# A change to a kernel

A Trainium2 kernel in raw Bass. Each change is traced through the code before it is run; then its result is given, and at the end why.

## The inputs

From the reference program:

~~~python
D_MODEL = 1024
BATCH = 1
SEQ = 128
DEPTH = 2
DEC_BATCH = 1
DEC_SEQ = 256
PAST_LEN = 128
GRID_W = 64
HA = 4
DHA = 64
A_W = HA * 2 * DHA
POOL_WINDOWS = (2, 4, 8, 16)
POOL_G = 4
POOL_GC = 128
POOL_W = POOL_G * POOL_GC
HC = 8
KVC = 2
REPC = HC // KVC
DHC = 64
WINDOW = 128
C_W = HC * DHC
N_BRANCH = 3
BRANCH_W = 512
QBLK = 128
SPLITS = (A_W, A_W, A_W, POOL_W, C_W, KVC * DHC, KVC * DHC)
IN_W = sum(SPLITS)
ROPE_BASE = 10000.0
ROT_HALF = 32
D_FF = 2816
N_EXP = 8
TOP_K = 2
D_FF_E = 1408
N_DENSE = (DEPTH + 1) // 2
N_MOE = DEPTH // 2
EPS = 1e-6
NEG_INF = -1e30
kernel_name = "hybrid_diffusion_prefix_step"
F32 = jnp.float32
_drawn_inputs = setup_inputs
def setup_inputs(seed: int = 0) -> dict:
    key = jax.random.key(seed)
    ks = iter(jax.random.split(key, 40))
    def nrm(shape, scale=1.0):
        return jax.random.normal(next(ks), shape, F32) * scale
    def gain(shape):
        return 1.0 + nrm(shape, 0.05)
    D = D_MODEL
    return {
        "x_prompt": nrm((BATCH, SEQ, D)),
        "x_sample": nrm((DEC_BATCH, DEC_SEQ, D)),
        "cache_diff_k": nrm((DEC_BATCH, DEPTH, PAST_LEN, HA, 2, DHA)),
        "cache_diff_v": nrm((DEC_BATCH, DEPTH, PAST_LEN, HA, 2 * DHA)),
        "cache_win_k": nrm((DEC_BATCH, DEPTH, PAST_LEN, KVC, DHC)),
        "cache_win_v": nrm((DEC_BATCH, DEPTH, PAST_LEN, KVC, DHC)),
        "c": nrm((DEC_BATCH, D)),
        "c_ctx": nrm((D,)),
        "w_ada": nrm((DEPTH, D, 6 * D), 0.5 * D ** -0.5),
        "b_ada": nrm((DEPTH, 6 * D), 0.01),
        "norm1_g": gain((DEPTH, D)),
        "norm2_g": gain((DEPTH, D)),
        "w_in": nrm((DEPTH, D, IN_W), D ** -0.5),
        "w_gate": nrm((DEPTH, D, N_BRANCH * D), D ** -0.5),
        "lam_p": nrm((DEPTH, 4, DHA), 0.1),
        "subln_g": gain((DEPTH, 2 * DHA)),
        "w_pool": nrm((DEPTH, POOL_G, POOL_GC, POOL_GC), POOL_GC ** -0.5),
        "pool_scale": gain((DEPTH, POOL_W)),
        "sink": nrm((DEPTH, HC), 0.5),
        "w_branch": nrm((DEPTH, N_BRANCH, BRANCH_W, D), BRANCH_W ** -0.5),
        "w_out": nrm((DEPTH, D, D), D ** -0.5),
        "w_ff_gate": nrm((N_DENSE, D, D_FF), D ** -0.5),
        "w_ff_up": nrm((N_DENSE, D, D_FF), D ** -0.5),
        "w_ff_down": nrm((N_DENSE, D_FF, D), D_FF ** -0.5),
        "w_router": nrm((N_MOE, D, N_EXP), D ** -0.5),
        "w_ex_gate": nrm((N_MOE, N_EXP, D, D_FF_E), D ** -0.5),
        "w_ex_up": nrm((N_MOE, N_EXP, D, D_FF_E), D ** -0.5),
        "w_ex_down": nrm((N_MOE, N_EXP, D_FF_E, D), D_FF_E ** -0.5),
        "final_g": gain((D,)),
    }
def setup_inputs(seed=0):
    import zlib
    import numpy as np
    out = dict(_drawn_inputs(seed))
    spreads = {}
    factors = {'cache_win_k': 3.122,
     'cache_win_v': 3.073,
     'b_ada': 2.898,
     'subln_g': 4.454,
     'pool_scale': 4.079,
     'sink': 22.681,
     'norm2_g': 2.674}
    for name, (base, spread) in spreads.items():
        noise = np.random.default_rng([zlib.crc32(name.encode()), seed]).standard_normal(out[name].shape)
        drawn = base * np.exp(spread * noise) if base else spread * noise
        out[name] = __import__('jax').numpy.asarray(drawn.astype(out[name].dtype))
    for name, factor in factors.items():
        out[name] = (out[name] * factor).astype(out[name].dtype)
    return out
~~~

## The kernel

This version passes the check below. Parts that the changes do not touch are left out, as marked.

~~~python
import math
from contextlib import ExitStack
import numpy as np
import concourse.bass as bass
from concourse import mybir
F32 = mybir.dt.float32
F32R = mybir.dt.float32r
ALU = mybir.AluOpType
ACT = mybir.ActivationFunctionType
X = mybir.AxisListType.X
P = 128
D = 1024
KD = D // P
DEPTH = 2
BLK = 3
T = BLK * P
GRID_W = 64
HA, DHA = 4, 64
HC, KVC, DHC = 8, 2, 64
# ... lines 20 to 29 left out
N_EXP = 8
N_HALF = D_FF // F_U
MAX_TASKS = N_EXP + (2 * T - 1) // (P + 1)
RING = 3
SLOT = 16 * P
# ... lines 35 to 40 left out
MRAW = 6
# ... lines 42 to 49 left out
ADA_SLOTS = (8, 4, 8, 7, 6, 6)
ADA_FROM = (0, 8, 12, 26, 36, 42, 20, 33)
GAP1, GAP2 = 6, 7
GAP_SLOTS = {GAP1: 6, GAP2: 3}
# ... lines 54 to 65 left out
SQS = (0, 1, 1 + N_HALF, 2 + N_HALF)
SQ0 = (0, BLK, BLK + 5 * N_HALF, BLK + 5 + 5 * N_HALF)
# ... lines 68 to 74 left out
SH1, SC1, G1, SH2, SC2, G2 = (8 * i for i in range(6))
def shape_constants():
    ident = np.eye(P, dtype=np.float32)
# ... lines 78 to 103 left out
    before = (q[:, None] < q[None, :]).astype(np.float32)
# ... lines 105 to 108 left out
C_MASK, C_ROPE, C_TRI, C_POOL = 128, 384, 512, 576
POOL_COLS = 4 * (T + 2 * P)
C_SLOT = C_POOL + POOL_COLS
SLOT_COLS = 2 * P + BLK
def prefix_step_kernel(nc, a, outs, const):
    y_prompt, y_sample, new_dk, new_dv, new_wk, new_wv = outs
    ctx = ExitStack()
    with ctx:
        top = [(nc.sbuf_base + 31) // 32 * 32]
        sb_end = nc.sbuf_base + nc.sbuf_bytes_remaining
        def at(name, cols, offset, dt=F32, shape=None):
            return nc.alloc_sbuf_tensor_at(name, [P] + list(shape or [cols]), dt, offset=offset)
        def place(name, shape, dt=F32):
            n = int(np.prod(shape)) * 4
            t = nc.alloc_sbuf_tensor_at(name, [P] + list(shape), dt, offset=top[0])
            top[0] += (n + 31) // 32 * 32
            return t
        def sem(name):
            return ctx.enter_context(nc.semaphore(name))
# ... lines 128 to 131 left out
        xT_at = top[0]
        xT = place("xT", [KD, T])
        hhi_at = top[0]
        hhi = place("hhi", [KD, T], F32R)
        hlo_at = top[0]
        hlo = place("hlo", [KD, T], F32R)
        scratch_at = top[0]
        macc = place("macc", [KD, T])
        gbuf_at = top[0]
        gbuf = place("gbuf", [4, T])
        oraw_at = top[0]
        oraw = place("oraw", [4, T])
        ohi_at = top[0]
        ohi = place("ohi", [4, T], F32R)
        olo_at = top[0]
        olo = place("olo", [4, T], F32R)
        rcol = place("rcol", [2, BLK])
        cst = place("cst", [C_POOL])
        ones = place("ones", [P])
        epsc = place("epsc", [1])
        wpool = place("wpool", [4, P])
        wrout = place("wrout", [KD, 32])
        selz = place("selz", [7 * N_EXP])
# ... lines 155 to 160 stand in the diff
        amul = place("amul", [DEPTH, 2, KD, 2])
        subg = place("subg", [DEPTH])
        sinkr = place("sinkr", [DEPTH, HC])
        lamp = place("lamp", [DEPTH, 2])
# ... lines 165 to 168 left out
        posx = place("posx", [BLK, N_EXP])
# ... lines 170 to 176 left out
        shared = top[0]
# ... lines 178 to 207 left out
        hidlo = at("hidlo", KF * T, shared + KF * T * 4, F32R, [KF, T])
        sil = at("sil", 2 * T, shared + 2 * KF * T * 4, shape=[2, T])
        val = at("val", 2 * T, shared + 2 * KF * T * 4 + 3072, shape=[2, T])
# ... lines 211 to 217 stand in the diff
        xgl = at("xgl", D, moe_at + 4 * D, F32R, [KD, P])
        xrow = at("xrow", D, moe_at + 8 * D)
        ymax = at("ymax", BLK * D, xT_at, shape=[BLK, D])
        ymin = at("ymin", BLK * D, scratch_at, shape=[BLK, D])
        esil = at("esil", 512, oraw_at)
        lrow = at("lrow", T, oraw_at)
# ... lines 224 to 229 stand in the diff
        owner = at("owner", NQ * N_EXP, gbuf_at + 1536, shape=[NQ, N_EXP])
        by_task = at("by_task", BLK * NQ * N_EXP, gbuf_at + 1536 + 4 * NQ * N_EXP, shape=[BLK, NQ, N_EXP])
        slotc_at = gbuf_at + 1536 + 4 * (BLK + 1) * NQ * N_EXP
        slotc = at("slotc", SLOT_COLS, slotc_at)
# ... lines 234 to 239 left out
        ssum = at("ssum", 2 * T, olo_at + 3072, shape=[2, T])
# ... lines 241 to 245 left out
        ident = cst[:, 0:P]
# ... lines 247 to 249 left out
        ps = ctx.enter_context(nc.psum_tensor("ps", [P, 8, 512], F32))
# ... lines 251 to 260 left out
        res_done, half_done, down_m = sem("res_done"), sem("half_done"), sem("down_m")
        rstd_ready, rms_bc = sem("rstd_ready"), sem("rms_bc")
        init_in, ones_set = sem("init_in"), sem("ones_set")
        x_tr, x_ev, v_tr, v_ev = sem("x_tr"), sem("x_ev"), sem("v_tr"), sem("v_ev")
        sil_zeroed, silc_ready, pick_ready = sem("sil_zeroed"), sem("silc_ready"), sem("pick_ready")
        sqs_done, mod_done = sem("sqs_done"), sem("mod_done")
        sq_done, ssq_done, xn_done, hf_done = sem("sq_done"), sem("ssq_done"), sem("xn_done"), sem("hf_done")
# ... lines 268 to 271 left out
        layer_in = [sem(f"layer_in{l}") for l in range(DEPTH)]
# ... lines 273 to 282 left out
        merge_top = sem("merge_top")
# ... lines 284 to 290 stand in the diff
        xr_in, xg_tr, xgh_done, xg_ready = sem("xr_in"), sem("xg_tr"), sem("xgh_done"), sem("xg_ready")
        token_part = sem("token_part")
        half_rows, half_high = sem("half_rows"), sem("half_high")
# ... lines 294 to 300 left out
        sil_done, hid_done, unit_done = sem("sil_done"), sem("hid_done"), sem("unit_done")
# ... lines 302 to 307 stand in the diff
        lam_done, lam_sums, chain_p = sem("lam_done"), sem("lam_sums"), sem("chain_p")
        rt_sub, rt_exp, wrout_in = sem("rt_sub"), sem("rt_exp"), sem("wrout_in")
# ... lines 310 to 377 left out
        def _(sp):
# ... lines 379 to 496 left out
            last = sp.value_load(tasks[0:1, NQ:NQ + 1], min_val=N_EXP - 1, max_val=MAX_TASKS - 1)
# ... lines 498 to 512 left out
        def _(pool):
# ... lines 514 to 533 left out
            pool.wait_ge(sil_zeroed, 2)
            pool.dma_start(wrout[:, :, 0:N_EXP], a["w_router"][0].rearrange("(k p) e -> p k e", p=P)).then_inc(wrout_in, 16)
            pool.wait_ge(res_done, 8)
            for half in range(2):
                pool.dma_start(yd.rearrange("(t p) d -> p t d", p=P)[:, :, 512 * half:512 * half + 512],
                               cst[:, 0:512].unsqueeze(1).to_broadcast([P, MAX_TASKS, 512])).then_inc(yd_out, 16)
            pool.wait_ge(unit_done, 8 + 8 * N_HALF)
            pool.wait_ge(gap_done, sum(GAP_SLOTS.values()))
# ... lines 542 to 551 stand in the diff
                               ).then_inc(rows_in, 16)
            pool.dma_start(rows[:, 2, :], a["final_g"].rearrange("(o d) -> o d", o=1).to_broadcast([P, D])
                           ).then_inc(rows_in, 16)
            def gather(n, col):
                pool.indirect_dma_start(xrow[:, :], None, h2d, bass.IndirectOffsetOnAxis(ap=idxi[:, col:col + 1], axis=0)
                                        ).then_inc(xr_in, 16)
            def store(q):
# ... lines 559 to 565 stand in the diff
            with pool.Fori(0, last) as q:
# ... lines 567 to 572 left out
            pool.wait_ge(yd_out, last * 16 + 32)
# ... lines 574 to 581 left out
        def _(pe):
# ... lines 583 to 588 left out
            def ada_product(phase, i):
                n, last, bank = ada_slot(phase, i), ADA_SLOTS[phase] - 1, 7
                if phase == 0:
                    i, last = i % 2, 1
# ... lines 593 to 599 left out
            def gap_product(phase, i):
                last = GAP_SLOTS[phase] - 1
# ... lines 602 to 626 left out
            def mean_squares(i):
                parts = [ssum[:, 0, :], macc[:, 6, :], macc[:, 7, :]]
                if i == 2:
                    parts[1:1] = [ssum[:, 1, :], macc[:, 4, :], macc[:, 5, :]]
                for n, part in enumerate(parts):
                    left = len(parts) - n
                    if n == 0:
                        pe.wait_ge(sqs_done, SQS[i])
                    elif left <= 4:
                        pe.wait_ge(sq_done, SQ0[i] + (3 if left > 2 else 6 - left))
                    for b in range(BLK):
                        t = slice(b * P, (b + 1) * P)
                        mm = pe.matmul(ps[:, sum_bank(i) + b, 0:1], part[:, t], ones[:, 0:1], start=(n == 0), stop=(left == 1))
                mm.then_inc(ssq_done, 1)
# ... lines 641 to 658 stand in the diff
                mm.then_inc(x2_tr, 1)
# ... lines 660 to 853 left out
            def head_squares(l):
                pe.wait_ge(osq_done, l + 1)
                for h in range(4):
                    g = slice(32 * h, 32 * h + 32)
                    mm = pe.matmul(ps[g, 4, 0:T], ones[:, 0:32], osq[:, h, :], start=True, stop=True,
                                   tile_position=(0, 32 * h))
# ... lines 860 to 931 left out
            def out_projection(l):
# ... lines 933 to 947 left out
                for j in range(2, 4):
                    n = out_slot(l, j)
# ... lines 950 to 981 stand in the diff
                for c in range(1, 4):
                    mm = pe.matmul(ps[:, 6, 0:32], ones[:, :], selz[:, 24 - 8 * c:56 - 8 * c], start=False, stop=(c == 3))
# ... lines 984 to 994 stand in the diff
            def slots_of(n):
                pe.wait_ge(gat_ready, n)
                pe.matmul(ps[:, 7, 0:1], gat[:, 0, :], ones[:, 0:1], start=True, stop=True).then_inc(idx_mm, 1)
# ... lines 998 to 1008 left out
            def expert_task(q, more):
# ... lines 1010 to 1070 left out
            def experts():
                first_rows()
                pe.wait_ge(pos_ready, 1)
                last = pe.value_load(tasks[0:1, NQ:NQ + 1], min_val=N_EXP - 1, max_val=MAX_TASKS - 1)
# ... lines 1075 to 1160 left out
            for l in range(DEPTH):
# ... lines 1162 to 1166 left out
                branch(l, 1)
# ... lines 1168 to 1175 stand in the diff
                    experts()
        @block.scalar
        def _(act):
# ... lines 1179 to 1220 left out
            def square(m0, m1):
                act.activation(macc[:, m0:m1, :], xT[:, m0:m1, :], ACT.Square).then_inc(sq_done, 1)
            def root(i):
                if i == 0:
                    act.wait_ge(sq_done, BLK)
                else:
                    act.wait_ge(ssq_done, i)
                sums = ps[:, sum_bank(i):sum_bank(i) + BLK, 0] if i else rcol[:, 1, :]
                act.activation(rcol[:, 0, :], sums, ACT.Sqrt, scale=1.0 / D, bias=epsc[:, 0:1]).then_inc(rms_done, 1)
            def residual_turned(b):
                act.wait_ge(x2_tr, b + 1)
                act.activation(xtok2[:, b, :], ps[:, 2 * b:2 * b + 2, :].rearrange("p a c -> p (a c)"), copy).then_inc(x2_ev, 1)
            def modulate(i):
# ... lines 1234 to 1241 stand in the diff
                            hi(win_turn(0, 1))
                        if p == 3:
                            hi(win_turn(0, 2))
                            act.activation(lamp[:, :, :], lamp[:, :, :], ACT.Exp).then_inc(v_ev, 1)
                        if p:
                            ada_group(p)
                        act.wait_ge(mods_ready, p + 1)
                    single = p == 0 and i in (1, 2)
                    if single:
                        act.wait_ge(mod_done, 4 * i + 1)
                        act.activation(hhi[:, 0, :], macc[:, 0, :], copy).then_inc(first_high, 1)
                    act.wait_ge(xn_done, 4 * i + p + 1)
                    k = 2 * p + single
                    for v, t in ((0, slice(P, T)), (1, slice(0, P))):
                        act.activation(macc[:, k, t], macc[:, k, t], ACT.Identity,
                                       scale=amul[:, l, which, k, v:v + 1],
# ... lines 1258 to 1266 stand in the diff
                    ada_end((GAP1, GAP2)[i - 1])
# ... lines 1268 to 1296 left out
            def turned_evac(l, ti):
# ... lines 1298 to 1300 left out
                if b1 > b0 + 1:
                    dst, scale = (qTA, DHA ** -0.5) if ti == 1 else (qTC, DHC ** -0.5)
# ... lines 1303 to 1333 left out
            def attention(l, kind):
                st0, it0, phase = 24 * l + 12 * kind, 24 * l + 12 * kind, 2 + 2 * l + kind
                def exps(t):
# ... lines 1337 to 1341 left out
                    for m in range(2):
                        x = act.activation(ebuf[:, p, m, k], ps[:, 2 * p + m, c], ACT.Exp,
                                           bias=small[:, p, m:m + 1], accum_out=small[:, p, 2 + m:3 + m])
# ... lines 1345 to 1430 left out
            def expert_task(q, more):
                n0 = UNITS_AT[1]
                for s in range(E_UNIT):
                    if s and (more or s + 2 < E_UNIT):
                        expert_hi(s + 2, q)
                    if s in (2, 6, 10):
                        c = s // 4
                        act.wait_ge(mm_done, q * E_UNIT + (n0 + s))
                        act.wait_ge(val_done, q * 3 + (c + 3))
                        act.activation(esil[:, 0:CHUNKS[c]], ps[:, 2 * (c % 2), 0:CHUNKS[c]], ACT.Silu).then_inc(esil_done, 1)
# ... lines 1441 to 1446 stand in the diff
                        gathered(q + 2, q * E_UNIT + (n0 + E_GU))
                    if s == E_UNIT - 3 and not more:
                        act.wait_ge(choice_tr, 1)
                        act.activation(gat[:, :, :].rearrange("p b c -> p (b c)"), ps[:, 7, 0:T], copy).then_inc(choice_ready, 1)
                        act.wait_ge(row_ready, 1)
                        for b in (1, 2, 0):
                            act.wait_ge(ymin_in[b], 16)
                            act.activation(ymin[:, b, :], ymin[:, b, :], ACT.Identity, scale=wrow[:, 0, b:b + 1]
                                           ).then_inc(ymin_scaled, 1)
                if more:
                    expert_hi(E_UNIT + 2, q)
                act.wait_ge(mm_done, q * E_UNIT + (n0 + E_UNIT))
                act.wait_ge(yd_out, q * 16 + 32)
                act.activation(ysb[:, 0:512], ps[:, 4, :], copy).then_inc(ya_ev, 1)
            def experts():
                act.activation(fin[:, 1, 0:1], epsc[:, :], copy).then_inc(ya_ev, 1)
# ... lines 1463 to 1473 stand in the diff
                    expert_task(q, True)
                expert_task(last, False)
                act.activation(fin[:, 1, 0:1], epsc[:, :], ACT.Sqrt)
                for b in range(BLK):
                    act.wait_ge(fin_x, b + 1)
                    act.activation(ysq[:, :], xtok2[:, b, :], ACT.Square, accum_out=fin[:, 0, b:b + 1]).then_inc(fin_sq, 1)
# ... lines 1480 to 1517 left out
            for l in range(DEPTH):
# ... lines 1519 to 1554 left out
                for half in range(2):
                    k = slice(4 * half, 4 * half + 4)
                    act.wait_ge(mm_done, gate_slot(l, 2, 1, 1) + 1)
                    act.wait_ge(merge_done, 6 * l + 5 + half)
                    act.activation(hhi[:, k, :], macc[:, k, :], copy, scale=0.5).then_inc(mh_done, 1)
# ... lines 1560 to 1566 stand in the diff
                        hi(out_slot(l, j + 2))
                    if j:
                        act.wait_ge(res_done, 8 * l + 2 * j)
                        square(2 * j - 2, 2 * j)
                table(ACT.Sqrt)
# ... lines 1572 to 1591 stand in the diff
        def _(dve):
            count = [0]
            def link(ins):
                count[0] += 1
                ins.then_inc(chain_v, 1)
                dve.wait_ge(chain_v, count[0])
            def lo(n):
# ... lines 1599 to 1601 left out
                dve.tensor_tensor(wlo[:, n % RING, :], raw[:, n % RING, :], whi[:, n % RING, :].bitcast(F32),
                                  ALU.subtract).then_inc(lo_done, 1)
# ... lines 1604 to 1610 left out
            def reciprocal_root(i):
                dve.wait_ge(rms_done, i + 1)
                dve.reciprocal(rcol[:, 1, :], rcol[:, 0, :]).then_inc(rstd_ready, 1)
            def scaled(i, p):
                dve.wait_ge(rms_bc, i + 1)
                ch = slice(2 * p, 2 * p + 2)
# ... lines 1617 to 1625 left out
            def first_channel(i):
# ... lines 1627 to 1632 left out
                x.then_inc(mod_done, 1)
                dve.tensor_tensor(macc[:, 1, :], xT[:, 1, :], ps[:, 6, 0:T], ALU.mult).then_inc(xn_done, 1)
                dve.wait_ge(first_high, i)
                dve.tensor_tensor(hlo[:, 0, :], macc[:, 0, :], hhi[:, 0, :].bitcast(F32), ALU.subtract).then_inc(first_ready, 1)
            def h_low(i, p):
                k = slice(2 * p + (p == 0 and i in (1, 2)), 2 * p + 2)
                dve.wait_ge(hf_done, 4 * i + p + 1)
                dve.tensor_tensor(hlo[:, k, :], macc[:, k, :], hhi[:, k, :].bitcast(F32), ALU.subtract).then_inc(h_ready, 1)
            def normalise(i):
                for p in range(4):
                    if p == 0 and i in (1, 2):
                        first_channel(i)
# ... lines 1645 to 1654 stand in the diff
                m = mods[:, l, c0:c1]
# ... lines 1656 to 1664 left out
            def first_modulations(g):
                dve.wait_ge(ada_read, g + 1)
                ch = slice(2 * g, 2 * g + 2)
# ... lines 1668 to 1805 left out
            def residual(l, n, j):
                for c in range(2):
# ... lines 1808 to 1812 left out
                    for v, t in ((0, slice(P, T)), (1, slice(0, P))):
# ... lines 1814 to 1824 stand in the diff
                gt, eq = (rcmp[:, i].rearrange("p b (e j) -> p b e j", e=8) for i in range(2))
                first_wins = tri.rearrange("p (e j) -> p e j", e=8).unsqueeze(1).to_broadcast(pairs)
# ... lines 1827 to 1832 left out
                link(dve.tensor_reduce(mx, lg, X, ALU.max))
                dve.tensor_tensor(lg, lg, mx.unsqueeze(2).to_broadcast([P, BLK, 8]), ALU.subtract).then_inc(rt_sub, 1)
# ... lines 1835 to 1842 stand in the diff
                link(dve.tensor_scalar(count, ps[:, 6, 24:32], 2 * P + 0.5, None, ALU.is_gt))
# ... lines 1844 to 1859 left out
                link(dve.tensor_tensor(base, slotc[:, P:P + NQ], base, ALU.subtract))
                link(dve.tensor_scalar(base, base, float(P), 1.0, ALU.mult, ALU.add))
# ... lines 1862 to 1867 stand in the diff
                link(x)
                link(dve.tensor_reduce(posq[:, :, :], by_task[:, :, :, :], X, ALU.add))
                link(dve.tensor_tensor(posq[:, :, :], posq[:, :, :], base.unsqueeze(1).to_broadcast([P, BLK, NQ]),
                                       ALU.subtract))
# ... lines 1872 to 1879 stand in the diff
                dve.wait_ge(rt_exp, 1)
# ... lines 1881 to 1911 left out
            def token_matrix(pos, q):
# ... lines 1913 to 1917 left out
                dve.tensor_tensor(gat[:, 0, :], gat[:, 0, :], gat[:, 1, :], ALU.add).then_inc(token_part, 1)
                dve.wait_ge(token_part, 2 * q + 2)
                dve.tensor_tensor(gat[:, 0, :], gat[:, 0, :], gat[:, 2, :], ALU.add).then_inc(gat_ready, 1)
# ... lines 1921 to 1923 left out
            def gathered_low(n):
# ... lines 1925 to 1935 stand in the diff
                dve.tensor_tensor(wlo[:, m % RING, 0:E_USED[m]], mraw[m % MRAW][:, 0:E_USED[m]],
                                  whi[:, m % RING, 0:E_USED[m]].bitcast(F32), ALU.subtract).then_inc(lo_done, 1)
            def expert_task(q, more):
                n0 = UNITS_AT[1]
                for s in range(E_UNIT):
# ... lines 1941 to 1948 left out
                    if s in (6, 10, 14):
                        c = (s - 6) // 4
                        dve.wait_ge(ehh_done, q * 3 + (c + 1))
                        k = slice(4 * c, 4 * c + CHUNKS[c] // P)
# ... lines 1953 to 1958 stand in the diff
                    if s == 6 and more:
# ... lines 1960 to 1978 left out
                dve.tensor_copy(ysb[:, 512:D], ps[:, 5, :]).then_inc(yv_ev, 1)
# ... lines 1980 to 1986 stand in the diff
                    link(dve.tensor_tensor(ymin[:, b, :], y, rows[:, 1 if b == 0 else 0, :], ALU.mult))
                    return dve.tensor_tensor(xtok2[:, b, :], xtok2[:, b, :], ymin[:, b, :], ALU.add)
# ... lines 1989 to 1992 left out
                def scaled(b):
                    dve.wait_ge(fin_std, b + 1)
# ... lines 1995 to 2001 stand in the diff
                    from_rows(b)
# ... lines 2003 to 2005 left out
            def units():
                n0 = UNITS_AT[0]
                for u in range(N_HALF):
                    def unit_lo(s):
                        used = len(DOWN[s - GU]) * D if GU <= s < UNIT else SLOT
                        dve.wait_ge(hi_done, u * UNIT + split_count(n0 + s + 1))
                        dve.tensor_tensor(wlo[:, s % RING, 0:used], raw[:, s % RING, 0:used],
                                          whi[:, s % RING, 0:used].bitcast(F32), ALU.subtract).then_inc(lo_done, 1)
# ... lines 2014 to 2025 left out
                    for m in range(KD):
# ... lines 2027 to 2036 left out
                        if m == 4:
                            dve.wait_ge(sq_done, u * 5 + (SQ0[1] + 7))
                            dve.tensor_tensor(ssum[:, :, :], macc[:, 0:2, :], macc[:, 2:4, :], ALU.add).then_inc(sqs_done, 1)
            dve.memset(rope_t[:, :, :], 0.0).then_inc(unit_done, 8)
# ... lines 2041 to 2046 stand in the diff
                dve.wait_ge(x_tr, b + 1)
                dve.tensor_copy(xT[:, :, b * P:(b + 1) * P],
# ... lines 2049 to 2051 left out
            for l in range(DEPTH):
# ... lines 2053 to 2088 left out
                for j in range(4):
# ... lines 2090 to 2093 left out
                    if j == 2:
                        first_sum(SQ0[2 * l + 1])
# ... lines 2096 to 2104 stand in the diff
                    units()
# ... lines 2106 to 2130 left out
~~~

## The check

Each version is built for the chip and then run in the instruction-level simulator with its race detector on. The run must end, and the outputs must be finite and agree with the reference within bounds. A version can fail by a data race, a semaphore race, a deadlock, NaN or inf, wrong values, a read of memory that it has not written, or a refusal by the build. The simulator fills memory that was never written with NaN and refuses most reads of bytes that still belong to an earlier tile.

## Change 1, to the kernel above

~~~diff
--- before.py
+++ after.py
@@ -155,6 +155,7 @@
         cols = place("cols", [DEPTH, R_END])
         sil32 = place("sil32", [KD, 62])
         pick = place("pick", [32])
+        onec = place("onec", [32])
         adarow = place("adarow", [256])
         turned = place("turned", [DEPTH, N_ADA, 2])
         mods = place("mods", [DEPTH, N_ADA, 2])
@@ -211,7 +212,14 @@
         mraw = [raw[:, j, :] for j in range(RING)] + [
             at(f"mraw{j}", SLOT, shared + 4 * SLOT * j)[:, :] for j in range(MRAW - RING)]
         rows = at("rows", 3 * D, shared + 4 * SLOT * (MRAW - RING), shape=[3, D])
-        h2tok = at("h2tok", BLK * D, hhi_at, shape=[BLK, D])
+        h2tok = at("h2tok", BLK * D, xT_at, shape=[BLK, D])
+        shrow = at("shrow", 2 * D, ohi_at, shape=[2, D])
+        modrow = at("modrow", 512, oraw_at)
+        over_at = shared + 4 * SLOT * (MRAW - RING) + 12 * D
+        murow = at("murow", 2 * D, over_at, shape=[2, D])
+        wr2 = at("wr2", 2 * KD * 32, over_at + 8 * D, shape=[2, KD, 32])
+        assert over_at + 8 * D + 8 * KD * 32 <= top[0] and ohi_at + 8 * D <= olo_at + 3072
+        hmod = at("hmod", D, scratch_at, shape=[KD, P])
         xtok2 = at("xtok2", BLK * D, hlo_at, shape=[BLK, D])
         moe_at = hhi_at
         xgh = at("xgh", D, moe_at, F32R, [KD, P])
@@ -224,6 +232,11 @@
         ysq = at("ysq", D, oraw_at + 5632)
         evalu = at("evalu", 512, oraw_at + 2048)
         gat = at("gat", T, oraw_at + 4096, shape=[BLK, P])
+        slot1 = at("slot1", P, oraw_at + 2048)
+        shrt = at("shrt", 2, oraw_at + 3328)
+        prompt = at("prompt", P, oraw_at + 2560)
+        shlog = at("shlog", 2 * N_EXP, oraw_at + 3072, shape=[2, N_EXP])
+        shdiff = at("shdiff", KD, oraw_at + 3200)
         ehh = at("ehh", KF * P, oraw_at + 5632, F32R, [KF, P])
         ehl = at("ehl", KF * P, oraw_at + 5632 + 4 * KF * P, F32R, [KF, P])
         NQ = MAX_TASKS + 2
@@ -284,7 +297,8 @@
         mh_done, merged_ready = sem("mh_done"), sem("merged_ready")
         rt_done, sel_ready = sem("rt_done"), sem("sel_ready")
         mraw_in = [sem(f"mraw_in{j}") for j in range(MRAW)]
-        h2_tr, h2_ev, h2_out, slotc_in, pos_mm = sem("h2_tr"), sem("h2_ev"), sem("h2_out"), sem("slotc_in"), sem("pos_mm")
+        h2_rows, h2_out, slotc_in, pos_mm = sem("h2_rows"), sem("h2_out"), sem("slotc_in"), sem("pos_mm")
+        wr2_ready, sh_mm, half_mod, h_mod = sem("wr2_ready"), sem("sh_mm"), sem("half_mod"), sem("h_mod")
         x2_tr, x2_ev, g2_tr, g2_ready = sem("x2_tr"), sem("x2_ev"), sem("g2_tr"), sem("g2_ready")
         g2_out, rows_in, rt_rows, lrow_ready = sem("g2_out"), sem("rows_in"), sem("rt_rows"), sem("lrow_ready")
         pos_ready, gat_ready, idx_mm, idx_ready = sem("pos_ready"), sem("gat_ready"), sem("idx_mm"), sem("idx_ready")
@@ -302,6 +316,7 @@
         y_out = sem("y_out")
         h2d = nc.dram_tensor("h2d", [T, D], F32).ap()
         g2d = nc.dram_tensor("g2d", [KD, 2 * P], F32).ap()
+        m2d = nc.dram_tensor("m2d", [KD, 4 * P], F32).ap()
         yd = nc.dram_tensor("yd", [MAX_TASKS * P, D], F32).ap()
         chain_v, chain_u, chain_m = sem("chain_v"), sem("chain_u"), sem("chain_m")
         rms_done, orms_done = sem("rms_done"), sem("orms_done")
@@ -542,10 +557,15 @@
             layer_loads(1)
             pool.wait_ge(merge_done, 6 * DEPTH)
             pool.dma_start(slotc[:, :], const[:, C_SLOT:C_SLOT + SLOT_COLS]).then_inc(slotc_in, 16)
-            pool.wait_ge(g2_ready, 1)
+            pool.wait_ge(g2_ready, 2)
+            pool.dma_start(m2d, modrow[0:KD, :]).then_inc(g2_out, 16)
             pool.dma_start(g2d, adarow[0:KD, :]).then_inc(g2_out, 16)
             pool.wait_ge(o_ready, 3 * DEPTH)
-            pool.wait_ge(g2_out, 16)
+            pool.wait_ge(g2_out, 32)
+            for i in (2, 3, 0, 1):
+                pool.dma_start((shrow if i < 2 else murow)[:, i % 2, :].rearrange("p (k c) -> p k c", k=KD),
+                               m2d.rearrange("(o k) (i c) -> i o k c", o=1, i=4)[i].to_broadcast([P, KD, P])
+                               ).then_inc(rows_in, 16)
             for v in range(2):
                 pool.dma_start(rows[:, v, :].rearrange("p (k c) -> p k c", k=KD),
                                g2d.rearrange("(o k) (v c) -> v o k c", o=1, v=2)[v].to_broadcast([P, KD, P])
@@ -559,7 +579,14 @@
                 pool.wait_ge(ya_ev, q + 2)
                 pool.wait_ge(yv_ev, q + 2)
                 pool.dma_start(yd[bass.ds(q * P, P), :], ysb[:, :]).then_inc(yd_out, 16)
-            pool.wait_ge(h2_out, 16)
+            pool.wait_ge(rows_in, 16 * 4)
+            pool.dma_start(h2d[0:P, :], shrow[:, 1, :]).then_inc(h2_out, 16)
+            pool.dma_start(h2d[P:T, :].rearrange("(b p) d -> p b d", p=P),
+                           shrow[:, 0, :].unsqueeze(1).to_broadcast([P, 2, D])).then_inc(h2_out, 16)
+            pool.wait_ge(h2_out, 32)
+            pool.wait_ge(h2_rows, BLK)
+            pool.dma_start(h2d.rearrange("(b p) d -> p b d", p=P), h2tok[:, :, :], accum_op=ALU.add).then_inc(h2_out, 16)
+            pool.wait_ge(h2_out, 48)
             pool.wait_ge(yd_out, 32)
             pool.wait_ge(pos_ready, 1)
             last = pool.value_load(tasks[0:1, NQ:NQ + 1], min_val=N_EXP - 1, max_val=MAX_TASKS - 1)
@@ -641,18 +668,11 @@
                 gap = {1: GAP1, 2: GAP2}.get(i)
                 if gap:
                     gap_product(gap, 0)
-                if i == 3:
-                    residual_turned(0)
                 spread(i)
                 if gap:
                     for n in range(1, GAP_SLOTS[gap]):
                         gap_product(gap, n)
-                if i == 3:
-                    for b in (1, 2):
-                        residual_turned(b)
             def residual_turned(b):
-                if b == 0:
-                    pe.wait_ge(res_done, 16)
                 for k in range(KD):
                     mm = pe.transpose(ps[:, 2 * b + k // 4, (k % 4) * P:(k % 4 + 1) * P],
                                       xT[:, k, b * P:(b + 1) * P], ident)
@@ -950,32 +970,62 @@
                     if l == 1 and j == 2:
                         pe.wait_ge(merge_done, 6 * DEPTH)
                         for v in range(2):
+                            pe.transpose(ps[0:KD, 6, v * P:(v + 1) * P], mods[:, 1, SH2:SH2 + KD, v], ident)
+                            pe.transpose(ps[0:KD, 6, (2 + v) * P:(3 + v) * P], amul[:, 1, 1, :, v], ident)
                             mm = pe.transpose(ps[0:KD, 7, v * P:(v + 1) * P], mods[:, 1, G2:G2 + KD, v], ident)
                         mm.then_inc(g2_tr, 1)
+                        pe.wait_ge(wrout_in, 16)
+                        for k in range(KD):
+                            g = 32 * (k % 4)
+                            mm = pe.matmul(ps[g:g + 32, 5, 0:2], wrout[:, k, :], mods[:, 1, SH2 + k, :], start=(k < 4),
+                                           stop=(k >= 4), tile_position=(0, g))
+                        mm.then_inc(sh_mm, 1)
+                    if l == 1 and j == 3:
+                        pe.wait_ge(g2_ready, 3)
+                        for v in range(2):
+                            mm = pe.matmul(ps[:, 6, v * N_EXP:(v + 1) * N_EXP], shrt[:, v:v + 1].to_broadcast([P, P]),
+                                           pick[:, 0:N_EXP], start=True, stop=True)
+                        mm.then_inc(sh_mm, 1)
                     pe.wait_ge(lo_done, split_count(n + 1))
                     pe.wait_ge(res_done, 8 * l + 2 * (j - 1))
                     wide(l, n, slot(n, KD), (hhi, hlo))
             def router():
-                pe.wait_ge(wrout_in, 16)
-                for k in range(KD):
-                    if k % 2 == 0:
-                        pe.wait_ge(chain_m, 8 * 3 + k + 2)
-                        pe.wait_ge(mod_done, 4 * 3 + k // 2 + 1)
+                def raw_logits(k):
                     g = 32 * (k % 4)
-                    mm = pe.matmul(ps[g:g + 32, 7, 0:T], wrout[:, k, :], macc[:, k, :], start=(k < 4), stop=(k >= 4),
-                                   tile_position=(0, g))
-                mm.then_inc(rt_rows, 1)
-                pe.wait_ge(lrow_ready, 1)
+                    for v, t in ((0, slice(P, T)), (1, slice(0, P))):
+                        mm = pe.matmul(ps[g:g + 32, 7, t], wr2[:, v, k, :], xT[:, k, t], start=(k < 4 and v == 0),
+                                       stop=(k in (6, 7) and v == 1),
+                                       tile_position=(0, g))
+                    return mm
+                def squares(part, g, last=False):
+                    return pe.matmul(ps[g:g + 32, 7, 0:T], onec[:, :], part, start=False, stop=last, tile_position=(0, g))
+                pe.wait_ge(wr2_ready, 1)
+                pe.wait_ge(res_done, 14)
+                for k in range(4):
+                    raw_logits(k)
+                for k in (4, 5):
+                    raw_logits(k)
+                pe.wait_ge(res_done, 15)
+                raw_logits(6)
+                pe.wait_ge(sqs_done, SQS[3])
+                squares(ssum[:, 0, :], 0)
+                pe.wait_ge(sq_done, SQ0[3] + 4)
+                squares(macc[:, 6, :], 32, True)
+                pe.wait_ge(res_done, 16)
+                raw_logits(7)
+                pe.wait_ge(sq_done, SQ0[3] + 5)
+                squares(macc[:, 7, :], 0, True).then_inc(rt_rows, 1)
                 for b in range(BLK):
-                    mm = pe.matmul(ps[:, 7, T + b * N_EXP:T + (b + 1) * N_EXP], lrow[:, b * P:(b + 1) * P], pick[:, 0:N_EXP],
-                                   start=True, stop=True)
-                mm.then_inc(rt_done, 1)
-                for b in range(BLK):
-                    pe.wait_ge(x2_ev, b + 1)
-                    for k in range(KD):
-                        mm = pe.transpose(ps[:, 2 * b + k // 4, (k % 4) * P:(k % 4 + 1) * P],
-                                          macc[:, k, b * P:(b + 1) * P], ident)
-                    mm.then_inc(h2_tr, 1)
+                    if b == 1:
+                        pe.wait_ge(lrow_ready, 1)
+                        for c in range(BLK):
+                            mm = pe.matmul(ps[:, 7, T + c * 9:T + (c + 1) * 9], lrow[:, c * P:(c + 1) * P], pick[:, 0:9],
+                                           start=True, stop=True)
+                        mm.then_inc(rt_done, 1)
+                    if b == 2:
+                        pe.wait_ge(wr2_ready, 2)
+                    residual_turned(b)
+                pe.matmul(ps[:, 6, :], ident, cst[:, 0:512], start=True, stop=True)
                 pe.wait_ge(sel_ready, 1)
                 pe.wait_ge(slotc_in, 16)
                 pe.matmul(ps[:, 6, 0:32], slotc[:, 0:P], selz[:, 24:56], start=True, stop=False)
@@ -984,11 +1034,12 @@
                 mm.then_inc(pos_mm, 1)
             def first_rows():
                 pe.wait_ge(gat_ready, 1)
-                pe.wait_ge(h2_ev, BLK)
+                pe.wait_ge(x2_ev, BLK)
+                pe.matmul(ps[:, 4, 0:P], ones[:, :], prompt[:, :], start=True, stop=True)
                 for k in range(KD):
                     for b in range(BLK):
-                        mm = pe.matmul(ps[:, 2 + k // 4, (k % 4) * P:(k % 4 + 1) * P], h2tok[:, b, k * P:(k + 1) * P],
-                                       gat[:, b, :], start=(b == 0), stop=(b == BLK - 1))
+                        mm = pe.matmul(ps[:, (2 if b else 0) + k // 4, (k % 4) * P:(k % 4 + 1) * P],
+                                       xtok2[:, b, k * P:(k + 1) * P], gat[:, b, :], start=(b < 2), stop=(b != 1))
                     if k == 3:
                         mm.then_inc(half_rows, 1)
                 mm.then_inc(xg_tr, 1)
@@ -1168,8 +1219,8 @@
                 attention(l, 1)
                 branch(l, 2)
                 out_projection(l)
-                mean_squares(2 * l + 1)
                 if l == 0:
+                    mean_squares(1)
                     units()
                 else:
                     router()
@@ -1234,8 +1285,6 @@
                 l, which = i // 2, i % 2
                 sh = (SH1, SH2)[which]
                 for p in range(4):
-                    if i == 3 and p < 2:
-                        residual_turned(p)
                     if i == 0:
                         if p == 1:
                             hi_part(1)
@@ -1258,9 +1307,8 @@
                                        bias=mods[:, l, sh + k, v:v + 1]).then_inc(chain_m, 1)
                     act.wait_ge(chain_m, 8 * i + 2 * p + 2)
                     act.wait_ge(mod_done, 4 * i + p + 1)
-                    if i < 3:
-                        ch = slice(k, 2 * p + 2)
-                        act.activation(hhi[:, ch, :], macc[:, ch, :], copy).then_inc(hf_done, 1)
+                    ch = slice(k, 2 * p + 2)
+                    act.activation(hhi[:, ch, :], macc[:, ch, :], copy).then_inc(hf_done, 1)
                     if i in (1, 2) and p == 1:
                         ada_rows((GAP1, GAP2)[i - 1])
                 if i in (1, 2):
@@ -1441,6 +1489,7 @@
                     if s in (6, 10, 14):
                         c = (s - 6) // 4
                         act.wait_ge(ht_done, q * 3 + (c + 1))
+                        act.wait_ge(h2_out, 32)
                         act.activation(ehh[:, 4 * c:4 * c + CHUNKS[c] // P, :].rearrange("p k c -> p (k c)"),
                                        ps[:, 6 + c % 2, 0:CHUNKS[c]], copy).then_inc(ehh_done, 1)
                     if s == 13 and more:
@@ -1463,11 +1512,14 @@
                 act.wait_ge(rt_sub, 1)
                 act.activation(rsm[:, :, 8:16], rsm[:, :, 8:16], ACT.Exp).then_inc(rt_exp, 1)
                 expert_hi(2, 0)
-                act.wait_ge(h2_out, 16)
                 for h in range(2):
                     act.wait_ge((half_rows, xg_tr)[h], 1)
-                    act.activation(xgh[:, 4 * h:4 * h + 4, :].rearrange("p k c -> p (k c)"), ps[:, 2 + h, :], copy
-                                   ).then_inc(half_high, 1)
+                    for k in range(4 * h, 4 * h + 4):
+                        act.activation(hmod[:, k, :], ps[:, 2 + h, (k % 4) * P:(k % 4 + 1) * P], ACT.Identity,
+                                       scale=amul[:, 1, 1, k, 0:1], bias=mods[:, 1, SH2 + k, 0:1]).then_inc(half_mod, 1)
+                for h in range(2):
+                    act.wait_ge(h_mod, h + 1)
+                    act.activation(xgh[:, 4 * h:4 * h + 4, :], hmod[:, 4 * h:4 * h + 4, :], copy).then_inc(half_high, 1)
                 act.wait_ge(pos_ready, 1)
                 last = act.value_load(tasks[0:1, NQ:NQ + 1], min_val=N_EXP - 1, max_val=MAX_TASKS - 1)
                 with act.Fori(0, last) as q:
@@ -1560,7 +1612,10 @@
                 for j in range(4):
                     if l == 1 and j == 2:
                         act.wait_ge(g2_tr, 1)
+                        act.activation(modrow[0:KD, :], ps[0:KD, 6, :], copy).then_inc(g2_ready, 1)
                         act.activation(adarow[0:KD, :], ps[0:KD, 7, 0:2 * P], copy).then_inc(g2_ready, 1)
+                        act.wait_ge(sh_mm, 1)
+                        act.activation(shrt[:, :], ps[:, 5, 0:2], copy).then_inc(g2_ready, 1)
                     if l == 1 and j >= 2:
                         expert_hi(j - 2, 0)
                     else:
@@ -1572,20 +1627,18 @@
                 for m in (6, 7):
                     act.wait_ge(res_done, 8 * l + m + 1)
                     square(m, m + 1)
-                root(2 * l + 1)
-                modulate(2 * l + 1)
                 if l == 0:
+                    root(1)
+                    modulate(1)
                     units()
                 else:
-                    residual_turned(2)
                     act.wait_ge(rt_rows, 1)
+                    act.wait_ge(g2_out, 32)
                     act.activation(lrow[:, :], ps[:, 7, 0:T], copy).then_inc(lrow_ready, 1)
+                    act.wait_ge(rt_done, 1)
+                    act.activation(rcol[:, 0, :], ps[:, 7, T + 8:T + 35:9], ACT.Sqrt, scale=1.0 / D, bias=epsc[:, 0:1]).then_inc(rms_done, 1)
                     for b in range(BLK):
-                        act.wait_ge(h2_tr, b + 1)
-                        act.activation(h2tok[:, b, :], ps[:, 2 * b:2 * b + 2, :].rearrange("p a c -> p (a c)"), copy
-                                       ).then_inc(h2_ev, 1)
-                    act.wait_ge(h2_ev, BLK)
-                    act.dma_start(h2d.rearrange("(b p) d -> p b d", p=P), h2tok[:, :, :]).then_inc(h2_out, 16)
+                        residual_turned(b)
                     experts()
             act.wait_ge(kv_out, 16 * 4 * DEPTH)
         @block.vector
@@ -1645,10 +1698,9 @@
                         continue
                     scaled(i, p)
                     shifted(i, p)
-                    if i < 3 and p:
+                    if p:
                         h_low(i, p - 1)
-                if i < 3:
-                    h_low(i, 3)
+                h_low(i, 3)
             def modulations(l, c0, c1, norms, read):
                 dve.wait_ge(ada_read, read)
                 b = cols[:, l, R_BADA + c0:R_BADA + c1].unsqueeze(2).to_broadcast([P, c1 - c0, 2])
@@ -1814,11 +1866,25 @@
                         x = dve.scalar_tensor_tensor(xT[:, m, t], ps[:, 2 * gate_pair(l, n) + c, t], mods[:, l, G1 + m, v:v + 1],
                                                      xT[:, m, t], ALU.mult, ALU.add)
                     x.then_inc(res_done, 1)
+            def router_weights():
+                dve.wait_ge(wrout_in, 16)
+                for v in range(2):
+                    x = dve.tensor_tensor(wr2[:, v], wrout[:, :, :], amul[:, 1, 1, :, v:v + 1].to_broadcast([P, KD, 32]), ALU.mult)
+                x.then_inc(wr2_ready, 1)
+                dve.wait_ge(slotc_in, 16)
+                dve.tensor_scalar(slot1[:, :], slotc[:, P:2 * P], 1.0, None, ALU.add)
+                link(dve.tensor_tensor(shdiff[:, :], mods[:, 1, SH2:SH2 + KD, 1], mods[:, 1, SH2:SH2 + KD, 0], ALU.subtract))
             def router():
+                reciprocal_root(3)
+                dve.wait_ge(rstd_ready, 2 * DEPTH)
+                dve.wait_ge(wr2_ready, 2)
                 dve.wait_ge(rt_done, 1)
                 lg, ex = rsm[:, :, 8:16], rsm[:, :, 8:16]
                 sel = selz[:, 24:48].rearrange("p (b e) -> p b e", b=BLK)
-                link(dve.tensor_copy(lg, ps[:, 7, T:T + BLK * 8].rearrange("p (b e) -> p b e", b=BLK)))
+                for b in range(BLK):
+                    x = dve.scalar_tensor_tensor(lg[:, b, :], ps[:, 7, T + b * 9:T + b * 9 + 8], rcol[:, 1, b:b + 1],
+                                                 shlog[:, int(b == 0), :], ALU.mult, ALU.add)
+                link(x)
                 mx = small[:, 0, 0:BLK]
                 pairs = [P, BLK, 8, 8]
                 mine, other = lg.unsqueeze(3).to_broadcast(pairs), lg.unsqueeze(2).to_broadcast(pairs)
@@ -1835,8 +1901,9 @@
                 dve.wait_ge(pos_mm, 1)
                 pos = ps[:, 6, 0:BLK * 8].rearrange("p (b e) -> p b e", b=BLK)
                 link(dve.scalar_tensor_tensor(posx[:, :, :], pos, 1.0, sel, ALU.add, ALU.mult))
+                dve.tensor_scalar(prompt[:, :], slot1[:, :], posx[:, 0, 0:1], None, ALU.is_equal)
                 for b in range(BLK):
-                    x = dve.tensor_scalar(gat[:, b, :], slotc[:, P:2 * P], 1.0, posx[:, b, 0:1], ALU.add, ALU.is_equal)
+                    x = dve.tensor_scalar(gat[:, b, :], slot1[:, :], posx[:, b, 0:1], rcol[:, 1, b:b + 1], ALU.is_equal, ALU.mult)
                 x.then_inc(gat_ready, 1)
                 count, first, behind = tk[:, 0, 0:8], tk[:, 1, 0:8], tk[:, 2, 0:8]
                 link(dve.tensor_scalar(tk[:, 3, 0:8], ps[:, 6, 24:32], P + 0.5, None, ALU.is_gt))
@@ -1862,6 +1929,7 @@
                 link(dve.tensor_scalar(tk[:, 3, 0:1], tk[:, 2, 7:8], -1.0, None, ALU.add))
                 dve.tensor_copy(tasks[:, 0:NQ], tk[:, 5, :])
                 dve.tensor_copy(tasks[:, NQ:NQ + 1], tk[:, 3, 0:1]).then_inc(pos_ready, 1)
+                first_modulated(0)
                 for b in range(BLK):
                     x = dve.tensor_tensor(by_task[:, b], owner[:, :, :], posx[:, b, :].unsqueeze(1).to_broadcast([P, NQ, 8]),
                                           ALU.mult)
@@ -1872,8 +1940,9 @@
                 dve.memset(fin[:, 0, 0:1], 0.0).then_inc(val_done, 3)
                 dve.memset(fin[:, 0, 1:2], 0.0).then_inc(ehid_done, 3)
                 dve.memset(fin[:, 0, 2:3], 0.0).then_inc(yv_ev, 1)
-                for h in range(2):
-                    first_low(h)
+                first_low(0)
+                first_modulated(1)
+                first_low(1)
             def shares():
                 ex, mx = rsm[:, :, 8:16], small[:, 0, 0:BLK]
                 sel = selz[:, 24:48].rearrange("p (b e) -> p b e", b=BLK)
@@ -1925,11 +1994,27 @@
                 dve.wait_ge(xgh_done, n - 1)
                 dve.tensor_tensor(xgl[:, :, :].rearrange("p k c -> p (k c)"), ps[:, 2:4, :].rearrange("p a c -> p (a c)"),
                                   xgh[:, :, :].rearrange("p k c -> p (k c)").bitcast(F32), ALU.subtract).then_inc(xg_ready, 2)
+            def first_modulated(h):
+                dve.wait_ge(half_mod, 4 * h + 4)
+                ks = range(4 * h, 4 * h + 4)
+                for k in ks:
+                    x = dve.scalar_tensor_tensor(hmod[:, k, :], ps[:, h, (k % 4) * P:(k % 4 + 1) * P], amul[:, 1, 1, k, 1:2],
+                                                 hmod[:, k, :], ALU.mult, ALU.add)
+                link(x)
+                for k in ks:
+                    x = dve.scalar_tensor_tensor(hmod[:, k, :], ps[:, 4, 0:P], shdiff[:, k:k + 1], hmod[:, k, :], ALU.mult, ALU.add)
+                x.then_inc(h_mod, 1)
             def first_low(h):
                 dve.wait_ge(half_high, h + 1)
                 k = slice(4 * h, 4 * h + 4)
-                dve.tensor_tensor(xgl[:, k, :].rearrange("p k c -> p (k c)"), ps[:, 2 + h, :],
-                                  xgh[:, k, :].rearrange("p k c -> p (k c)").bitcast(F32), ALU.subtract).then_inc(xg_ready, 1)
+                dve.tensor_tensor(xgl[:, k, :], hmod[:, k, :], xgh[:, k, :].bitcast(F32), ALU.subtract).then_inc(xg_ready, 1)
+            def normed_rows(b):
+                if b == 0:
+                    dve.wait_ge(rows_in, 16 * 7)
+                    dve.wait_ge(x2_tr, BLK)
+                dve.wait_ge(x2_ev, b + 1)
+                dve.scalar_tensor_tensor(h2tok[:, b, :], xtok2[:, b, :], rcol[:, 1, b:b + 1], murow[:, int(b == 0), :],
+                                         ALU.mult, ALU.mult).then_inc(h2_rows, 1)
             def expert_lo(s, q):
                 m = s % E_UNIT
                 dve.wait_ge(hi_done, q * E_UNIT + split_count(UNITS_AT[1] + s + 1))
@@ -1953,6 +2038,8 @@
                         dve.tensor_tensor(ehl[:, k, :].rearrange("p k c -> p (k c)"), ps[:, 6 + c % 2, 0:CHUNKS[c]],
                                           ehh[:, k, :].rearrange("p k c -> p (k c)").bitcast(F32), ALU.subtract
                                           ).then_inc(ehid_done, 1)
+                    if s in (3, 4, 5) and isinstance(q, int):
+                        normed_rows(s - 3)
                     if s == 2 and more:
                         dve.wait_ge(xg_tr, q + 1)
                         token_matrix(lambda b: posq[:, b, bass.ds(q + 1, 1)], q)
@@ -1980,7 +2067,8 @@
             def experts():
                 dve.wait_ge(pos_ready, 1)
                 last = dve.value_load(tasks[0:1, NQ:NQ + 1], min_val=N_EXP - 1, max_val=MAX_TASKS - 1)
-                with dve.Fori(0, last) as q:
+                expert_task(0, True)
+                with dve.Fori(1, last) as q:
                     expert_task(q, True)
                 expert_task(last, False)
                 def gated(b, y):
@@ -1995,7 +2083,7 @@
                     link(dve.reciprocal(fin[:, 1, b:b + 1], fin[:, 1, b:b + 1]))
                     dve.scalar_tensor_tensor(xtok2[:, b, :], xtok2[:, b, :], fin[:, 1, b:b + 1], rows[:, 2, :],
                                              ALU.mult, ALU.mult).then_inc(fin_y, 1)
-                dve.wait_ge(rows_in, 48)
+                dve.wait_ge(rows_in, 16 * 7)
                 dve.wait_ge(others_sum, 3)
                 link(gated(0, ymax[:, 0, :]))
                 for b in range(BLK):
@@ -2041,6 +2129,9 @@
             dve.memset(sil32[:, :, :], 0.0).then_inc(sil_zeroed, 1)
             dve.memset(wrout[:, :, :], 0.0).then_inc(sil_zeroed, 1)
             dve.memset(selz[:, :], 0.0)
+            dve.memset(onec[:, :], 0.0).then_inc(sil_zeroed, 1)
+            dve.wait_ge(sil_zeroed, 3)
+            dve.memset(onec[:, 8:9], 1.0)
             dve.wait_ge(const_in, 16)
             dve.tensor_reduce(pick[:, :], ident.rearrange("p (j v) -> p v j", v=32), X, ALU.add).then_inc(pick_ready, 1)
             for b in range(BLK):
@@ -2096,9 +2187,15 @@
                     if j == 3:
                         second_sum(SQ0[2 * l + 1])
                     residual(l, out_slot(l, j), j)
-                reciprocal_root(2 * l + 1)
-                normalise(2 * l + 1)
+                    if l == 1 and j == 1:
+                        router_weights()
+                    if l == 1 and j == 2:
+                        dve.wait_ge(sh_mm, 2)
+                        dve.tensor_copy(shlog[:, :, :], ps[:, 6, 0:2 * N_EXP].rearrange("p (v e) -> p v e", v=2)
+                                        ).then_inc(wr2_ready, 1)
                 if l == 0:
+                    reciprocal_root(1)
+                    normalise(1)
                     modulations(0, 5 * KD, N_ADA, (), ada_turn(GAP1))
                     modulations(1, 0, 2 * KD, (0,), ada_turn(GAP1))
                 if l == 0:
~~~

### Trace

1. Inventory, in diff order:
- `onec` [32] is added.
- `h2tok` moves to `xT_at`. `shrow`, `modrow`, `murow`, `wr2` and `hmod` are new overlays.
- `slot1`, `shrt`, `prompt`, `shlog` and `shdiff` go inside oraw.
- Semaphores `h2_rows`, `wr2_ready`, `sh_mm`, `half_mod`, `h_mod` and DRAM `m2d` are new.
- Pool: `m2d` store, four broadcast loads on `rows_in`, shift rows into `h2d`, then an accumulate.
- PE: bank 6 and 5 products at j=2 and 3, raw logits and squares in bank 7, `first_rows` in banks 0 to 4.
- ACT: modrow, shrt, root from bank 7, `hmod`, and an `h2_out` wait before `ehh`.
- DVE: `router_weights`, shlog, scaled `gat`, `first_modulated`, `normed_rows`, first task unrolled, onec memsets.

2. Byte ranges in oraw: modrow 0..2048, slot1 2048..2560, prompt 2560..3072, shlog 3072..3136, shdiff 3200..3232, shrt 3328..3336, gat 4096..5632. The new ones are disjoint. `evalu` covers 2048..4096 and is written in the tasks, after `first_modulated(1)` has waited on `half_mod`, itself behind the PE's read of prompt. `lrow` covers modrow, and ACT first does `act.wait_ge(g2_out, 32)`, the full total of the two stores that read modrow and adarow.

3. Does `shrow` (ohi_at to ohi_at+8192, so olo_at+2048) land on operands still read? Pool waits `g2_out` 32, which needs `g2_ready`, which needs `g2_tr` from PE at j=2, behind branch 2. Matmuls complete in program order, so those reads are over. `ssum` begins at olo_at+3072. `ehh` starts at oraw_at+5632 and overlaps shrow; `act.wait_ge(h2_out, 32)` covers both shrow readers, since the third DMA is issued only after 32. `ehl` follows `ehh_done`.

4. Can `h2tok` overwrite xT too early? `normed_rows(0)` waits `x2_tr` 3, and PE's logits precede its transposes. ACT's squares precede its `x2_ev`, which is also awaited. Size 3*1024*4 = 12288 equals xT. `hmod` is 4096 bytes of macc channels 0 to 2; squares read channels 6 and 7 and ssum before `rt_rows`. These close.

5. Bank 6 and 5 at j=2 and 3. PE writes 6 and 7, then `sh_mm` in bank 5. ACT copies modrow, adarow and shrt, making `g2_ready` 3. PE at j=3 waits 3 before rewriting bank 6. DVE copies shlog after `sh_mm` 2 and gives `wr2_ready` 2; PE waits 2 before the bank 6 ident product. The waits `res_done, 8 * l + 2 * (j - 1)` suit two alternating pairs; the definition of `gate_pair` is left out. No cycle: ACT at j=2 reaches shrt before waiting `res_done` 12.

6. Bank 7 logits. For quadrant 0, k=0 v=0 has start and writes columns 128..383. v=1 has no start and finds cleared bits, so it overwrites 0..127. k=4 and the squares accumulate. For the logits, quadrants 1, 2, 3 are alike. `onec` column 8 puts sums of squares in row 8, where padded `wr2` is zero. `pick[:, 0:9]` gathers columns T+9c..T+9c+8, and ACT reads `T + 8:T + 35:9`, three values. The fourth `rms_done` meets `reciprocal_root(3)`. ACT's read precedes `rstd_ready`, so DVE and ACT do not meet in that bank.

7. Values. `shlog[int(b == 0)]` picks v=1 for the prompt. `hmod` gets amul0*x+sh0, then amul1*x_prompt, then (sh1-sh0) times the prompt mask from bank 4. That is the wanted row. `murow[1]` is amul v=1, from i=3.

8. `first_rows` banks: b=0 goes to 0 and 1, b=1,2 to 2 and 3. After k=3 banks 0 and 2 are complete, and `half_rows` frees ACT and DVE onto them. `xg_ready` 1 arrives while DVE still has bank 1 to read. Could the first task write bank 1 then? ACT's esil for chunk 0 reads bank 0 after two slots, and a slot is four k of 512, so slot 0 fills only bank 0 and slot 1 should need the second half. The PE body is left out; nothing printed shows a conflict.

9. `sil_zeroed`: pool waits 2, met by the first two in-order DVE memsets; the third only adds. DVE waits 3 before writing `onec[:, 8:9]`. Closed.

10. Pool's `rows_in`. In order, Pool issues murow 2, murow 3, shrow 0, shrow 1, then rows v=0, rows v=1, then `rows[:, 2, :]` from final_g. Each carries `then_inc(rows_in, 16)` and no wait stands between them. That is seven DMAs in flight and a total of 112. Only afterwards comes `pool.wait_ge(rows_in, 16 * 4)`, followed by `pool.dma_start(h2d[0:P, :], shrow[:, 1, :])`. Does 64 mean the first four have landed? In the Trainium skill's DMA page, a DMA's 16 are separate engine increments, and two DMAs in flight on one semaphore can fill each other's count. It adds that being on the same queue orders nothing. So 64 can be made of a mix of separate engine increments from the seven, with shrow 1 still being written.

11. Is another wait able to order it? `h2_out`, `h2_rows` and `yd_out` waits all come after the two shrow reads. `h2_rows` itself depends on DVE's `rows_in` 16*7, the full total, but it guards only the accumulate. Nothing printed stands between. The old consumer waited 48 of 48; g2_out waits 32 of 32. This wait is the one partial threshold on a shared DMA semaphore. Elsewhere `mraw_in[j]` and `ymin_in[b]` are one semaphore per item.

12. Remaining: the DVE loop becomes task 0 plus `Fori(1, last)`. `last` is at least 7, so the trip counts match the others. `isinstance(q, int)` fires only for task 0. Pool blocks on `h2_rows` before gathering, and DVE reaches s=5 of task 0 without needing a gather. The accumulate is on Pool, the SWDGE side, as required. Whether a key/value store still reads bytes under `wr2` is in left-out lines.

13. Weighing: the spaces, banks and values close on printed lines. The wait on `rows_in` at 64 with 112 outstanding can be met by different increments on any schedule of issue, and it is the sole guard of the shrow reads. The forecast is a semaphore race at that wait, with the unordered shrow read as its consequence. The doubt is whether the checker treats DMAs of one queue as finishing in order.

Verdict before the run: it fails with a semaphore race (chance of passing: 36 in 100).

### Result

The version failed with a semaphore race.

~~~text
SemaphoreRace: Pool (I-1045) waits for semaphore $201 rows_in >= 64, which can be met by Pool (I-1037) (incremented it to 16), Pool (I-1038) (incremented it to 32), Pool (I-1039) (incremented it to 48), Pool (I-1040) (incremented it to 64) and also by Pool (I-1040) (incremented it to 64), Pool (I-1041) (incremented it to 80), Pool (I-1042) (incremented it to 96), Pool (I-1043) (incremented it to 112): on hardware the wait may pass after either.
~~~

## Trying a fix

Step 10 found it: the Pool wait `rows_in >= 64` (I-1045) can be met by I-1037 to I-1040, or with the help of I-1041 to I-1043, which raise the count to 112. A repair must count all seven loads before `shrow` is read.

~~~diff
--- before.py
+++ after.py
@@ -580,5 +580,5 @@
                 pool.wait_ge(yv_ev, q + 2)
                 pool.dma_start(yd[bass.ds(q * P, P), :], ysb[:, :]).then_inc(yd_out, 16)
-            pool.wait_ge(rows_in, 16 * 4)
+            pool.wait_ge(rows_in, 16 * 7)
             pool.dma_start(h2d[0:P, :], shrow[:, 1, :]).then_inc(h2_out, 16)
             pool.dma_start(h2d[P:T, :].rearrange("(b p) d -> p b d", p=P),
~~~

All seven loads are issued before the wait, and none needs anything that Pool does later, so 112 is reachable and only the full set meets it. The DVE waits already use 16 * 7. No memory or semaphore is added. The remaining risk is a fault that this one hid, in the `wr2` overlay over left-out buffers, a left-out count or the values; the printed lines show none. Chance of passing: 77 in 100.

The patched version passed the check.

The run confirms the full count; the patched version was not run on a chip. It cures the fault but adds more order than needed: the `shrow` stores now wait for both `rows` loads and `final_g`, an overlap given up. "A repair must count all seven loads" is false: the wait and stores placed straight after the fourth load would also do.

## Why change 1 failed

The deciding rule comes from the Trainium skill's page "DMA: Bandwidth & Descriptors": DMAs in flight on one semaphore fill each other's counts, and one queue does not order their completion. Before the change, `rows_in` counted three loads and its printed consumer waited for 48, the full total; `h2d` was stored by ACT from `h2tok` after `h2_ev` reached `BLK`.

A chip could be harmed too (not run). `h2d` could receive stale `shrow` bytes, and the accumulate would add `h2tok` onto them.

The trace in hindsight. The forecast was right, and step 10 decided it.

Step 11 rightly found no other guard, but is false in "the one partial threshold on a shared DMA semaphore". `h2_out` is also awaited at 32 of 48, though its third DMA is issued only after Pool's own wait for 32.

Step 10 goes too far in "being on the same queue orders nothing". Within one ring, a later packet's write comes after an earlier packet's read. What the queue does not order is the completion of the loads' writes, and that is all the forecast needs.

Step 2 is false in "`lrow` covers modrow". `lrow` is 384 × 4 = 1536 bytes and `modrow` is 2048; the `g2_out` wait still orders the two.

Step 8's bank 1 question and step 12's key/value store rested on left-out lines. The result settles step 13's doubt for this wait: in judging it, the checker does not take the increments of one queue's DMAs on `rows_in` as landing in order. The patched version leaves those overlays and banks unchanged, and it passed.

To carry over. When a change adds DMAs to an existing semaphore and waits for part of the count, add up every increment that is not ordered after that wait. If the total exceeds the threshold, and an extra increment is not ordered after the increments that the wait counts either, the wait can pass before the intended transfers have landed.
